# A change to a kernel

A Trainium2 kernel in raw Bass. Each change is traced through the code before it is run; then its result is given, and at the end why.

## The inputs

From the reference program:

~~~python
D_MODEL = 1024
BATCH = 1
SEQ = 256
DEPTH = 1
HEAD_DIM = 64
N_HEADS_MOBA = 8
N_HEADS_SB = 8
MOBA_WIDTH = N_HEADS_MOBA * HEAD_DIM
SB_WIDTH = N_HEADS_SB * HEAD_DIM
N_BRANCHES = 2
IN_WIDTH = 3 * MOBA_WIDTH + 3 * SB_WIDTH + N_BRANCHES * D_MODEL
MOBA_BLOCK = 256
MOBA_TOPK = 3
MOBA_Q_CHUNK = 16
SB_Q_BLOCK = 128
D_FF = 2816
CONV_WIDTH = 3
REL_BUCKETS = 32
REL_MAX_DIST = 128
NORM_EPS = 1e-6
NEG_INF = -1e30
DEPTH_2 = 2
GRID_W = 64
CTX_LEN = 256
EPS = 1e-6
A_WIDTH = D_MODEL // 2
A_CONV_W = 31
B_GROUPS = 4
B_WIDTH = D_MODEL // 2
B_GROUP_DIM = B_WIDTH // B_GROUPS
C_WIDTH = D_MODEL // 2
C_CONV_W = 3
N_Q_HEADS = (D_MODEL // 2) // HEAD_DIM
N_KV_HEADS = max(N_Q_HEADS // 4, 1)
Q_GROUP = N_Q_HEADS // N_KV_HEADS
ATT_WIDTH = N_Q_HEADS * HEAD_DIM
KV_WIDTH = N_KV_HEADS * HEAD_DIM
WINDOW = 128
BLOCK = 128
ROPE_BASE = 10000.0
NEG_INF_2 = -1e30
EVEN_IN = 3 * A_WIDTH + 2 * B_WIDTH
EVEN_MIX = A_WIDTH + B_WIDTH
ODD_MIX = C_WIDTH + ATT_WIDTH
def setup_inputs(seed=0):
    out = dict(first_inputs(seed))
    for name, value in second_inputs(seed + 1).items():
        if name != "x":
            out[name + "_2"] = value
    return out
def setup_inputs(seed=0):
    import zlib
    import numpy as np
    out = dict(_drawn_inputs(seed))
    spreads = {}
    factors = {'b_conv': 4.628,
     'ctx_2': 16.248,
     'c_ctx_2': 7.575,
     'e_norm_2': 8.0,
     'e_b_mod_2': 5.238,
     'e_a_conv_b_2': 8.0,
     'e_a_ln_g_2': 8.0,
     'e_a_ln_b_2': 8.0,
     'e_a_pw_b_2': 8.0,
     'o_norm_2': 7.673,
     'o_b_mod_2': 3.637,
     'o_sink_2': 8.0,
     'final_norm_2': 8.43}
    for name, (base, spread) in spreads.items():
        noise = np.random.default_rng([zlib.crc32(name.encode()), seed]).standard_normal(out[name].shape)
        drawn = base * np.exp(spread * noise) if base else spread * noise
        out[name] = __import__('jax').numpy.asarray(drawn.astype(out[name].dtype))
    for name, factor in factors.items():
        out[name] = (out[name] * factor).astype(out[name].dtype)
    return out
~~~

## The kernel

This version passes the check below. Parts that the changes do not touch are left out, as marked.

~~~python
import numpy as np
from contextlib import ExitStack
import concourse.bass as bass
from concourse import mybir
F32 = mybir.dt.float32
F32R = mybir.dt.float32r
BF16 = mybir.dt.bfloat16
ALU = mybir.AluOpType
ACT = mybir.ActivationFunctionType
AX_X = mybir.AxisListType.X
P = 128
T = 256
D = 1024
KT = D // P
HD = 64
NH = 8
FF_STEPS = 11
CHUNK = 2048
RAW = 4
SPL = 3
EPS = 1e-6
NEG = -1e30
BIG = 3.0e38
QK = 0.125
LIN_QKV, LIN_GATE, LIN_BR, LIN_OUT, LIN_FFN = 0, 12, 20, 24, 28
LIN_EIN = LIN_FFN + 3 * FF_STEPS
LIN_PW = LIN_EIN + 10
LIN_EOUT = LIN_PW + 1
LIN_OIN = LIN_EOUT + 4
LIN_OOUT = LIN_OIN + 13
N_LIN = LIN_OOUT + 4
OIN_CHUNK = {u: c for c, u in enumerate((0, 1, 2, 4, 5, 7, 8, 10, 12, 14))}
MOD_FIRST = 8
N_MOD = 48
LIN_OPEN = 1
ADA_SC_M, ADA_SH_M, ADA_GT_M, ADA_SH_F, ADA_SC_F, ADA_GT_F = 0, 4, 8, 12, 16, 20
E_SC, E_SH, E_GT, O_SC, O_SH, O_GT = 24, 28, 32, 36, 40, 44
CONV_W = 31
CONV_VECTOR = {2: [(0, 0, 13)], 3: [(0, 13, 25)], 4: [(0, 25, 31), (2, 0, 4)], 5: [(2, 4, 16)], 6: [(2, 16, 28)],
               7: [(2, 28, 31), (3, 0, 14)], 8: [(3, 14, 31)]}
CONV_SCALAR = {2: [(1, 0, 7)], 3: [(1, 7, 14)], 4: [(1, 14, 21)], 5: [(1, 21, 28)], 6: [(1, 28, 31), (3, 0, 6)],
               7: [(3, 6, 17)], 8: [(3, 17, 28)], 9: [(3, 28, 31)]}
PRODS = 3
def stream_order():
    order = [("lin", 0)] + [("mod", m) for m in range(MOD_FIRST)]
    m = MOD_FIRST
    for j in range(LIN_BR + 2):
# ... lines 48 to 66 left out
ORDER = stream_order()
RAW_OF_LIN = [0] * N_LIN
RAW_OF_MOD = [0] * N_MOD
for _r, (_kind, _n) in enumerate(ORDER):
    (RAW_OF_LIN if _kind == "lin" else RAW_OF_MOD)[_n] = _r
VEC_SIZES = [("mod_bias", 4 * N_MOD), ("g_mix", 8), ("g_ffn", 8), ("g_final", 8),
# ... lines 73 to 75 left out
VEC = {}
# ... lines 77 to 80 left out
N_VEC = _at
# ... lines 82 to 86 left out
def mod_col(m, t, v):
    return 4 * m + 2 * t + v
def build(nc, xs_d, cond_d, vec_d, rel_d, w_d, fw_d, c0_d, c1_d, c2_d, c3_d, diff_d, out_d):
    ctx = ExitStack()
    with ctx:
        def sb(name, shape, dt=F32):
            return ctx.enter_context(nc.sbuf_tensor(name, shape, dt))
        sems = {}
        def sem(name):
            if name not in sems:
                sems[name] = ctx.enter_context(nc.semaphore(name))
            return sems[name]
# ... lines 99 to 103 left out
        g_hi = sb("g_hi", [P, 2, T], F32R)
        g_lo = sb("g_lo", [P, 2, T], F32R)
# ... lines 106 to 115 left out
        arena = sb("arena", [P, 10496])
        att = sb("att", [P, 7 * 384])
        rstd = sb("rstd", [P, 2 * T])
        bank = [ctx.enter_context(nc.psum_tensor(f"bank{i}", [P, 512], F32)) for i in range(4)]
        wide = ctx.enter_context(nc.psum_tensor("wide", [P, 4, 512], F32))
# ... lines 121 to 128 left out
        TREV = 3
# ... lines 130 to 137 left out
        cv = arena[:, 3072:3584].rearrange("p (t n) -> p t n", n=T)
# ... lines 139 to 144 left out
        UW = T + 30
# ... lines 146 to 168 left out
        def col(name, i):
            return vec[:, bass.ds(VEC[name] + i, 1)]
        def modc(m, t, v=0):
            return modv[:, mod_col(m, t, v):mod_col(m, t, v) + 1]
        def shift_col(base, k, v=0):
            return modc(base + k // 2, k % 2, v)
        def conv_part(t, k, engine):
            acc, src = conv[:, t, :].rearrange("p (s n) -> p s n", s=2), u_pad[:, t, :, k:k + T]
            if t == 3:
                s = 0 if engine == "vector" else 1
                acc, src = acc[:, s, :], src[:, s, :]
            return acc, src
        def mod_row(base, v):
            return modv[:, 4 * base:4 * base + 16].rearrange("p (k v) -> p k v", v=2)[:, :, v]
        class Steps:
            def __init__(self, eng, name):
                self.eng, self.sem, self.base, self.off = eng, sem(name), 0, 0
            def mark(self, ins):
                self.base += 1
                ins.then_inc(self.sem, 1)
            def value(self):
                return self.off + self.base
            def wait(self):
                self.eng.wait_ge(self.sem, self.value())
            def enter(self, i, per):
                self.off, self.per, self.start = i * per, per, self.base
            def leave(self, count):
                assert self.base - self.start == self.per, (self.base, self.start, self.per)
                self.base = self.start + self.per * count
                self.off = 0
        NORMS = {"mix": (0, 0, 0, (ADA_SH_M, 0), 0), "even_ctx": (1, 1, 24, (E_SH, 1), 24),
# ... lines 200 to 202 left out
        def square_tmp(name):
            return gain_sq if name == "odd_ctx" else norm_tmp
        def squares_before(n):
            return KT * (n + (n > 3))
        block = ctx.enter_context(nc.Block())
        @block.sync
        def _(sp):
            def load(r, slot, freed=None):
                if freed is not None:
                    sp.wait_ge(sem("lo_done" if freed[0] == "lin" else "mod_done"), freed[1] + 1)
                src = w_d[bass.ds(r, 1), :, :].rearrange("a p n -> (a p) n")
                sp.dma_start(raw[:, slot, :], src).then_inc(sem(f"arrived{slot}"), 16)
# ... lines 215 to 232 left out
                sp.dma_start(out_d[:, 4 * half:4 * half + 4, :], xs[:, 4 * half:4 * half + 4, 0:T]).then_inc(sem("stored"), 16)
            sp.wait_ge(sem("stored"), 32)
        @block.gpsimd
        def _(pool):
            pool.memset(zeros[:, :], 0.0).then_inc(sem("zeros_set"), 1)
            for h in range(NH):
                pool.wait_ge(sem("sb_ln"), h + 1)
                pool.wait_ge(sem("sb_relu"), h + 1)
                nc.gpsimd.tensor_tensor(sb_r, sb_r, sb_t, ALU.add).then_inc(sem("sb_sum"), 1)
                pool.wait_ge(sem("sb_sum"), h + 1)
                nc.gpsimd.tensor_tensor(sb_r, sb_r, past, ALU.mult).then_inc(sem("sb_kept"), 1)
            def product(c):
                pool.wait_ge(sem("gelu_done"), c + 1)
                pool.wait_ge(sem("value_conv"), c + 1)
                nc.gpsimd.tensor_tensor(cv, cv, cg, ALU.mult).then_inc(sem("ffn_mult"), 1)
            product(0)
            with pool.Fori(0, FF_STEPS - 1) as i:
                product(i + 1)
            pool.wait_ge(sem("ffn_down_evac"), 8)
            pool.memset(u_pad[:, :, :, 0:15], 0.0).then_inc(sem("pads_set"), 1)
            pool.memset(u_pad[:, :, :, 15 + T:UW], 0.0).then_inc(sem("pads_set"), 1)
            n = 0
            for t in (1, 3):
                pool.wait_ge(sem("conv_opened"), 1 if t == 1 else 2)
                for k in range(1, CONV_W):
                    acc, _ = conv_part(t, k, "scalar")
                    pool.wait_ge(sem("prod_ready"), n + 1)
                    if n:
                        pool.wait_ge(sem("prod_used"), n)
                    prod = conv_prod[n % PRODS]
                    prod = prod.rearrange("p (s n) -> p s n", s=2) if t == 1 else prod[:, 0:T]
                    nc.gpsimd.tensor_tensor(acc, acc, prod, ALU.add).then_inc(sem("prod_used"), 1)
                    n += 1
            for g in range(4):
                pool.wait_ge(sem("y_b_raw"), g + 1)
                pool.wait_ge(sem("ein_evac"), 10)
                nc.gpsimd.tensor_tensor(y_b[:, g, :], y_b[:, g, :], sgate[:, 4 + g, :], ALU.mult).then_inc(sem("y_b"), 1)
        @block.scalar
        def _(act):
# ... lines 272 to 278 left out
            def split(j, slot=None, rslot=None, arrived=None):
                if isinstance(j, int):
                    if j >= N_LIN:
                        return
                    r = RAW_OF_LIN[j]
                    slot, rslot, arrived = j % SPL, r % RAW, 16 * (r // RAW + 1)
                act.wait_ge(sem(f"arrived{rslot}"), arrived)
                if not isinstance(j, int) or j >= SPL:
                    act.wait_ge(sem("lin_done"), LIN_OPEN + j - (SPL - 1))
                nc.scalar.copy(w_hi[:, slot, :], raw[:, rslot, :]).then_inc(sem("hi_done"), 1)
            preloads = []
            def preload(func):
                preloads.append(func)
                c = 39 + len(preloads)
                me.mark(nc.scalar.activation(small[:, c:c + 1], eps_col, func))
            def squares(name, ready):
                n, s = NORMS[name][:2]
                preload(ACT.Ln)
                for k in range(KT):
                    for sname, v in ready(k):
                        act.wait_ge(sem(sname), v)
                    nc.scalar.activation(square_tmp(name)[:, k, :], xs[:, k, s * T:(s + 1) * T],
                                         ACT.Square).then_inc(sem("squares"), 1)
            def rstd_of(name):
                n, s = NORMS[name][:2]
                act.wait_ge(sem("sumsq"), n + 1)
                out = rstd[:, s * T:(s + 1) * T]
                me.mark(nc.scalar.activation(out, bank[2 + s][:, s * T:(s + 1) * T], ACT.Ln, bias=EPS_AP, scale=1.0 / D))
                me.wait()
                nc.scalar.activation(out, out, ACT.Exp, scale=-0.5).then_inc(sem("rstd_ready"), 1)
            def shift_hi(name):
                n, s, _, (sh, v), before = NORMS[name]
                for k in range(KT):
                    act.wait_ge(sem("normed"), before + k + 1)
                    nc.scalar.activation(h_hi[:, k, s * T:(s + 1) * T], norm_tmp[:, k, :], ACT.Identity,
                                         bias=shift_col(sh, k, v), scale=1.0).then_inc(sem("norm_hi"), 1)
            eps_col = small[:, 63:64]
            eps2_col = small[:, 59:60]
            EPS_AP = eps_col
# ... lines 318 to 325 left out
            def load_trev(h):
                act.dma_start(trev[:, h % TREV, :], bass.AP(diff_d.tensor, 384 * h, [[1, P], [1, T]])
                              ).then_inc(sem(f"trev_loaded{h % TREV}"), 16)
# ... lines 329 to 336 left out
            with act.Fori(0, 2) as i:
                for n in range(6):
                    j = 6 * i + n
                    r_ahead = MOD_FIRST + 4 * ((n + 2) // 3) + (n + 2) % 3
                    split(j + 2, (n + 2) % SPL, r_ahead % RAW, 32 * i + 16 * (r_ahead // RAW + 1))
                    act.wait_ge(sem("lin_done"), LIN_OPEN + j + 1)
                    nc.scalar.copy(proj[:, bass.ds(j, 1), :].rearrange("p a n -> p (a n)"),
                                   bank[n % 2][:, :]).then_inc(sem("proj_evac"), 1)
# ... lines 345 to 390 left out
                    act.wait_ge(sem("lin_done"), LIN_OPEN + j + 1)
# ... lines 392 to 419 left out
            def conv_first(which, dst, c):
                for t in range(2):
                    tile = 2 * c + t + (22 if which else 0)
                    nc.scalar.activation(dst[:, t, :], bank[which][:, t * T:(t + 1) * T], ACT.Identity,
                                         bias=col("b_conv", tile), scale=col("w_conv", 88 + tile)).then_inc(sem("tap2"), 1)
            split(LIN_FFN + 2)
            act.wait_ge(sem("lin_done"), LIN_OPEN + LIN_FFN + 1)
            conv_first(0, cv, 0)
            split(LIN_FFN + 3)
            act.wait_ge(sem("lin_done"), LIN_OPEN + LIN_FFN + 2)
# ... lines 430 to 433 left out
            nc.scalar.copy(g_hi[:, :, :], cv).then_inc(sem("g_hi_done"), 1)
# ... lines 435 to 438 left out
                act.wait_ge(sem("lin_done"), LIN_OPEN + j + 1)
                act.wait_ge(sem("g_lo_done"), i + 1)
                conv_first(0, cv, i + 1)
                split(j + 3, (j0 + 3) % SPL, (r0 + 4) % RAW, 16 * i + 16 * ((r0 + 4) // RAW + 1))
                act.wait_ge(sem("lin_done"), LIN_OPEN + j + 2)
# ... lines 444 to 448 left out
                act.wait_ge(sem("lin_done"), LIN_OPEN + j + 3)
                nc.scalar.copy(g_hi[:, :, :], cv).then_inc(sem("g_hi_done"), 1)
# ... lines 451 to 470 left out
            def chunk_banks(i):
                b = 2 * (i % 2)
                return wide[:, b:b + 2, :]
            def fourier_evac(g):
                for s in range(2):
                    act.wait_ge(sem("four_a"), 2 * g + s + 1)
                    if g:
                        act.wait_ge(sem("four_b"), g)
                    nc.scalar.copy(four[s], bank[2 * s][:, :]).then_inc(sem("four_ready"), 1)
            def fourier_out(g):
                act.wait_ge(sem("four_b"), g + 1)
                nc.scalar.copy(y_b[:, g, :], bank[1][:, :]).then_inc(sem("y_b_raw"), 1)
            n_prod = 0
            for i in range(10):
                split(LIN_EIN + i + 2)
                for t, k0, k1 in CONV_SCALAR.get(i, ()):
                    act.wait_ge(sem("glu_done"), 1 if t == 1 else 2)
                    act.wait_ge(sem("pads_set"), 2)
                    for k in range(k0, k1):
# ... lines 490 to 500 left out
                        n_prod += 1
                act.wait_ge(sem("lin_done"), LIN_OPEN + LIN_EIN + i + 1)
                src = chunk_banks(i)
                if i < 4 and i % 2 == 0:
# ... lines 505 to 540 left out
            for t in range(4):
                act.wait_ge(sem("y_a"), t + 1)
                nc.scalar.copy(h_hi[:, 4 + t, :], ln_tmp[:, t, :]).then_inc(sem("y_hi"), 1)
            act.wait_ge(sem("lin_done"), LIN_OPEN + LIN_PW + 1)
            for t in range(4):
                act.wait_ge(sem("y_b"), t + 1)
# ... lines 547 to 557 left out
            for i in range(3):
                j = LIN_OIN + i
                split(j + 2)
                act.wait_ge(sem("lin_done"), LIN_OPEN + j + 1)
                if i < 2:
                    nc.scalar.copy(q_raw[:, 512 * i:512 * (i + 1)], wide[:, i, :]).then_inc(sem("q_raw"), 1)
# ... lines 564 to 567 left out
            def window_pt(u):
                act.wait_ge(sem("wt_done"), u + 1)
                if u >= 2:
                    act.wait_ge(sem("wpv_done"), u - 1)
                nc.scalar.copy(w_pt[u % 2], bank[2 + u % 2][:, :]).then_inc(sem("wpt_ready"), 1)
            for u in range(18):
# ... lines 574 to 582 left out
                                         accum_out=small[:, 32 + 2 * (u % 2):33 + 2 * (u % 2)]).then_inc(sem("wexp"), 1)
                    t, b = (u // 2) % 4, u // 8
                    nc.scalar.activation(small[:, 33 + 2 * (u % 2):34 + 2 * (u % 2)], nb, ACT.Exp, scale=1.0,
                                         bias=col("sink", t + 4 * b)).then_inc(sem("wexp"), 1)
                if c is not None:
                    act.wait_ge(sem("lin_done"), LIN_OPEN + LIN_OIN + 3 + c + 1)
                    src = wide[:, c % 2, :].rearrange("p (t n) -> p t n", n=T)
                    if c < 4 and c % 2 == 0:
                        nc.scalar.copy(ccx[:, c:c + 2, 1:1 + T], src).then_inc(sem("oin_evac"), 1)
                    elif c in (4, 5):
                        nc.scalar.copy(cb[:, 2 * c - 8:2 * c - 6, :], src).then_inc(sem("oin_evac"), 1)
                    elif c >= 6:
                        nc.scalar.copy(cg_ag[:, 2 * (c - 6):2 * (c - 6) + 2, :], src).then_inc(sem("oin_evac"), 1)
                if 1 <= u < 17:
                    window_pt(u - 1)
            for half in range(2):
                g = cg_ag[:, 4 * half:4 * half + 4, :]
                nc.scalar.activation(g, g, ACT.Silu).then_inc(sem("silu_gates"), 1)
            act.wait_ge(sem("y_c"), 1)
            nc.scalar.copy(h_hi[:, 0:4, 0:T], y_c).then_inc(sem("yo_hi"), 1)
            act.wait_ge(sem("y_d"), 1)
            nc.scalar.copy(h_hi[:, 4:8, 0:T], rot_tmp.rearrange("p (t n) -> p t n", n=T)).then_inc(sem("yo_hi"), 1)
            for i in range(4):
                split(LIN_OOUT + i + 2)
            squares("last", lambda k: [("oout_evac", k + 1)])
            rstd_of("last")
        @block.vector
        def _(dve):
            me = Steps(dve, "dve_steps")
            def mod(m, rslot, arrived, j, slot, both=None):
                if both is None:
# ... lines 614 to 618 left out
                if not isinstance(j, int) or j >= SPL:
                    dve.wait_ge(sem("lin_done"), LIN_OPEN + j - (SPL - 1))
                if not isinstance(m, int) or m:
                    dve.wait_ge(sem("mod_done"), m)
# ... lines 623 to 631 left out
            def mods_before(j):
                r, mods = RAW_OF_LIN[j] - 1, []
                while r > MOD_FIRST and ORDER[r][0] == "mod":
                    mods.insert(0, ORDER[r][1])
                    r -= 1
                return mods
            def mod_static(m, j):
                r = RAW_OF_MOD[m]
                mod(m, r % RAW, 16 * (r // RAW + 1), j, j % SPL)
            def split(j, slot=None, rslot=None, mod_before=None, done=0):
                if isinstance(j, int):
                    if j >= N_LIN:
                        return
                    slot, rslot = j % SPL, RAW_OF_LIN[j] % RAW
                if isinstance(j, int):
                    for mod_before in mods_before(j)[done:]:
                        mod_static(mod_before, j)
                    mod_before = (mods_before(j) or [None])[-1]
                if mod_before is not None:
                    dve.wait_ge(sem("mod_done"), mod_before + 1)
                dve.wait_ge(sem("hi_done"), j + 1)
                nc.vector.tensor_tensor(w_lo[:, slot, :], raw[:, rslot, :], w_hi[:, slot, :].bitcast(F32),
                                        ALU.subtract).then_inc(sem("lo_done"), 1)
            def coefficients(at, gain, scale_cols):
                nc.vector.scalar_tensor_tensor(coef[:, at:at + 8], scale_cols, 1.0, vec[:, VEC[gain]:VEC[gain] + 8],
                                               ALU.add, ALU.mult).then_inc(sem("coef_ready"), 1)
            batches = []
            def mod_bias(m0, m1):
                one = m0 < E_SC or m0 >= O_GT
                dve.wait_ge(sem("mod_done"), m1)
                a, b = 4 * m0, 4 * m1
                dst, bias = modv[:, a:b], vec[:, VEC["mod_bias"] + a:VEC["mod_bias"] + b]
                if one:
                    dst, bias = (z.rearrange("p (c v) -> p c v", v=2)[:, :, 0] for z in (dst, bias))
                nc.vector.tensor_tensor(dst, dst, bias, ALU.add).then_inc(sem("mod_biased"), 1)
                batches.append(m1)
                dve.wait_ge(sem("mod_biased"), len(batches))
            def norm(name, coefs_before, scale=None, rstd_of=None):
# ... lines 670 to 674 left out
                for k in range(KT + 2):
# ... lines 676 to 679 left out
                    if k >= 2:
                        dve.wait_ge(sem("norm_hi"), before + k - 1)
                        nc.vector.scalar_tensor_tensor(h_lo[:, k - 2, s * T:(s + 1) * T], norm_tmp[:, k - 2, :],
                                                       shift_col(sh, k - 2, v),
                                                       h_hi[:, k - 2, s * T:(s + 1) * T].bitcast(F32),
                                                       ALU.add, ALU.subtract).then_inc(sem("norm_lo"), 1)
            nc.vector.memset(rel[32:33, :], 1.0).then_inc(sem("rel_one"), 1)
            nc.vector.memset(small[:, 59:60], EPS * EPS).then_inc(sem("eps_set"), 1)
# ... lines 688 to 706 left out
            for h in range(NH + 1):
# ... lines 708 to 721 left out
                if h >= 3 and h % 2:
                    pair = (h - 3) // 2
                    dve.wait_ge(sem("att_hi"), pair + 1)
                    nc.vector.tensor_tensor(h_lo[:, pair::4, T:2 * T], wide[:, 3, :].rearrange("p (a n) -> p a n", a=2),
                                            h_hi[:, pair::4, T:2 * T].bitcast(F32), ALU.subtract).then_inc(sem("att_lo"), 1)
                if h == NH:
                    break
# ... lines 729 to 739 left out
            nc.vector.tensor_tensor(h_lo[:, 3::4, T:2 * T], wide[:, 3, :].rearrange("p (a n) -> p a n", a=2),
                                    h_hi[:, 3::4, T:2 * T].bitcast(F32), ALU.subtract).then_inc(sem("att_lo"), 1)
            mod_bias(8, 20)
            coefficients(8, "g_ffn", mod_row(ADA_SC_F, 0))
            for i in range(4):
                split(LIN_BR + i + 2)
                n, two = i // 2, i % 2
                dve.wait_ge(sem("lin_done"), LIN_OPEN + LIN_BR + i + 1)
                if i == 0:
                    dve.wait_ge(sem("gates_ready"), 1)
# ... lines 750 to 754 left out
                else:
# ... lines 756 to 761 left out
                    nc.vector.tensor_tensor(h_lo[:, 4 * n:4 * n + 4, 0:T], m.rearrange("p (k n) -> p k n", n=T),
                                            h_hi[:, 4 * n:4 * n + 4, 0:T].bitcast(F32),
                                            ALU.subtract).then_inc(sem("mixed_lo"), 1)
            for i in range(4):
                split(LIN_OUT + i + 2)
                dve.wait_ge(sem("lin_done"), LIN_OPEN + LIN_OUT + i + 1)
                for t in range(2):
                    k = 2 * i + t
                    nc.vector.scalar_tensor_tensor(xs[:, k, 0:T], bank[i % 2][:, t * T:(t + 1) * T], shift_col(ADA_GT_M, k),
                                                   xs[:, k, 0:T], ALU.mult, ALU.add).then_inc(sem("out_evac"), 1)
            norm("ffn", 2)
            def conv_taps(which, dst, c, first):
                dve.wait_ge(sem("tap2"), 4 * c + 2 * which + 2)
                for t in range(2):
                    tile = 2 * c + t + (22 if which else 0)
                    me.mark(nc.vector.scalar_tensor_tensor(dst[:, t, 1:T], bank[which][:, t * T:(t + 1) * T - 1],
                                                           col("w_conv", 44 + tile), dst[:, t, 1:T], ALU.mult, ALU.add))
                me.wait()
                for t in range(2):
                    tile = 2 * c + t + (22 if which else 0)
                    ins = nc.vector.scalar_tensor_tensor(dst[:, t, 2:T], bank[which][:, t * T:(t + 1) * T - 2],
                                                         col("w_conv", tile), dst[:, t, 2:T], ALU.mult, ALU.add)
                    if t == 0:
                        me.mark(ins)
                ins.then_inc(sem("gate_conv" if which else "value_conv"), 1)
            def product_lo(c):
                dve.wait_ge(sem("g_hi_done"), c + 1)
                nc.vector.tensor_tensor(g_lo[:, :, :], cv, g_hi[:, :, :].bitcast(F32), ALU.subtract).then_inc(sem("g_lo_done"), 1)
            split(LIN_FFN + 2)
            conv_taps(0, cv, 0, True)
            split(LIN_FFN + 3)
            conv_taps(1, cg, 0, True)
            product_lo(0)
            j0, r0 = LIN_FFN + 2, RAW_OF_LIN[LIN_FFN + 2]
            with dve.Fori(0, FF_STEPS - 1) as i:
                me.enter(i, 7)
                j = 3 * i + j0
                mod(i + E_SH + 1, (r0 + 2) % RAW, 16 * i + 16 * ((r0 + 2) // RAW + 1), j + 2, (j0 + 2) % SPL, True)
                split(j + 2, (j0 + 2) % SPL, (r0 + 3) % RAW, i + E_SH + 1)
                conv_taps(0, cv, i + 1, False)
                split(j + 3, (j0 + 3) % SPL, (r0 + 4) % RAW)
                conv_taps(1, cg, i + 1, False)
                split(j + 4, (j0 + 4) % SPL, (r0 + 5) % RAW)
                product_lo(i + 1)
            me.leave(FF_STEPS - 1)
            mod_bias(20, 24)
            mod_bias(24, 36)
            coefficients(16, "e_norm", mod_row(E_SC, 0))
            coefficients(24, "e_norm", mod_row(E_SC, 1))
            split(LIN_EIN + 1)
            dve.wait_ge(sem("coef_ready"), 3)
            nc.vector.tensor_tensor(coef[:, 16:24], coef[:, 16:24], vec[:, VEC["g_final"]:VEC["g_final"] + 8],
                                    ALU.mult).then_inc(sem("coef_ready"), 1)
            for k in range(KT):
                if k % 2 == 0:
                    if k < 6:
                        dve.wait_ge(sem("down_bank"), k // 2 + 1)
                    else:
                        dve.wait_ge(sem("lin_done"), LIN_OPEN + LIN_EIN)
                nc.vector.scalar_tensor_tensor(xs[:, k, 0:T], wide[:, k // 2, (k % 2) * T:(k % 2 + 1) * T],
                                               shift_col(ADA_GT_F, k), xs[:, k, 0:T], ALU.mult,
# ... lines 823 to 859 left out
            for t in range(6):
                if t < 4:
                    nc.vector.tensor_tensor(conv[:, t, :], conv[:, t, :], rstd[:, :], ALU.mult).then_inc(sem("ln_scaled"), 1)
                if t >= 2:
                    dve.wait_ge(sem("u_hi"), t - 1)
                    nc.vector.tensor_tensor(h_lo[:, t - 2, :], conv[:, t - 2, :], h_hi[:, t - 2, :].bitcast(F32),
                                            ALU.subtract).then_inc(sem("u_lo"), 1)
            for t in range(4):
                if t < 3:
                    dve.wait_ge(sem("pw_tile"), t + 1)
                else:
                    dve.wait_ge(sem("lin_done"), LIN_OPEN + LIN_PW + 1)
                nc.vector.scalar_tensor_tensor(ln_tmp[:, t, :], wide[:, t, :], col("pw_b", t), sgate[:, t, :],
                                               ALU.add, ALU.mult).then_inc(sem("y_a"), 1)
                dve.wait_ge(sem("y_hi"), t + 1)
                nc.vector.tensor_tensor(h_lo[:, 4 + t, :], ln_tmp[:, t, :], h_hi[:, 4 + t, :].bitcast(F32),
                                        ALU.subtract).then_inc(sem("y_lo"), 1)
            for t in range(4):
                dve.wait_ge(sem("y_hi"), 5 + t)
                nc.vector.tensor_tensor(h_lo[:, t, :], y_b[:, t, :], h_hi[:, t, :].bitcast(F32),
                                        ALU.subtract).then_inc(sem("y_lo"), 1)
            split(LIN_PW + 2)
            for i in range(4):
                split(LIN_EOUT + i + 2)
                dve.wait_ge(sem("lin_done"), LIN_OPEN + LIN_EOUT + i + 1)
                for t in range(2):
                    for s in range(2):
# ... lines 887 to 917 left out
            for u in range(16):
# ... lines 919 to 927 left out
                if c in (1, 3):
                    dve.wait_ge(sem("lin_done"), LIN_OPEN + LIN_OIN + 3 + c + 1)
                    dve.wait_ge(sem("oin_evac"), c // 2 + 1)
                    dst = ccx[:, c - 1:c + 1, 1:1 + T]
                    nc.vector.tensor_tensor(dst, dst, wide[:, 1, :].rearrange("p (t n) -> p t n", n=T),
                                            ALU.mult).then_inc(sem("ccx_done"), 1)
# ... lines 934 to 943 left out
                    dve.wait_ge(sem("ccx_done"), 2)
# ... lines 945 to 952 left out
                    dve.wait_ge(sem("oin_evac"), 4)
                    me.mark(nc.vector.tensor_tensor(y_c, y_c, cb, ALU.mult))
            dve.wait_ge(sem("silu_gates"), 1)
            me.wait()
            nc.vector.tensor_tensor(y_c, y_c, cg_ag[:, 0:4, :], ALU.mult).then_inc(sem("y_c"), 1)
            dve.wait_ge(sem("silu_gates"), 2)
# ... lines 959 to 968 left out
                dve.wait_ge(sem("lin_done"), LIN_OPEN + LIN_OOUT + i + 1)
# ... lines 970 to 978 left out
        def _(pe):
            mm = nc.tensor.matmul
            ident, ones = c0[:, 0:P], c0[:, P:2 * P]
            def triple(out, w, x, start, stop, skip=False):
                for n, (a, b) in enumerate(((0, 0), (0, 1), (1, 0))):
                    last = mm(out, w[a], x[b], start=start and n == 0, stop=stop and n == 2, skip_group_check=skip)
                return last
            def whl(slot, a, n):
                return w_hi[:, slot, a:a + n], w_lo[:, slot, a:a + n]
            def hhl(k, a, n):
                return h_hi[:, k, a:a + n], h_lo[:, k, a:a + n]
            def features(j, slot, outs, a, n, order=None, ready=None):
                pe.wait_ge(sem("lo_done"), j + 1)
                order = order or [(k, k) for k in range(KT)]
                for m in range(2):
                    for i, (k, hk) in enumerate(order):
                        if ready and m == 0:
                            ready(hk)
                        last = triple(outs[m], whl(slot, 256 * k + P * m, P), hhl(hk, a, n), i == 0, i == KT - 1)
                last.then_inc(sem("lin_done"), 1)
            def tokens(j, slot, outs, a):
                pe.wait_ge(sem("lo_done"), j + 1)
                for m in range(2):
                    for k in range(KT):
                        last = triple(outs[m], hhl(k, a + P * m, P), whl(slot, 256 * k, 256), k == 0, k == KT - 1)
                last.then_inc(sem("lin_done"), 1)
            def halves(b):
                return b[:, 0:T], b[:, T:2 * T]
            def sum_squares(name):
                n, s = NORMS[name][:2]
                if n and s == 0:
                    pe.wait_ge(sem("rstd_ready"), n)
                for k in range(KT):
                    pe.wait_ge(sem("squares"), squares_before(n) + k + 1)
                    last = mm(bank[2 + s][:, s * T:(s + 1) * T], ones, square_tmp(name)[:, k, :], start=(k == 0), stop=(k == KT - 1))
                    if n == 0 and k == 0:
                        last.then_inc(sem("lin_done"), LIN_OPEN)
                last.then_inc(sem("sumsq"), 1)
            def tile_ready(name):
                return lambda k: pe.wait_ge(sem("norm_lo"), NORMS[name][4] + k + 1)
            pe.wait_ge(sem("rel_loaded"), 32)
            pe.wait_ge(sem("rel_one"), 1)
# ... lines 1021 to 1023 left out
            def qkv_step(i, n):
                j = 6 * i + n
                if not isinstance(i, int) or j >= 2:
                    pe.wait_ge(sem("proj_evac"), j - 1)
                if n < 4:
                    features(j, n % SPL, halves(bank[n % 2]), 0, T, ready=tile_ready("mix") if j == 0 else None)
                else:
                    tokens(j, n % SPL, halves(bank[n % 2]), 0)
# ... lines 1032 to 1034 left out
            def q_of(h, branch, a, b):
                t, p0 = h // 2, HD * (h % 2)
                return proj[p0:p0 + HD, 6 * branch + t // 2, (t % 2) * T + a:(t % 2) * T + b]
            def k_of(h, branch, a, b):
                t, p0 = h // 2, HD * (h % 2)
                return proj[p0:p0 + HD, 6 * branch + 2 + t // 2, (t % 2) * T + a:(t % 2) * T + b]
            def v_of(h, branch, m):
                return proj[:, 6 * branch + 4 + h // 4, m * T + (h % 4) * HD:m * T + (h % 4 + 1) * HD]
            def weighted_values(h):
                pe.wait_ge(sem("pt_ready"), h + 1)
                pe.wait_ge(sem("aw_ready"), h + 1)
                if h >= 2 and h % 2 == 0:
                    pe.wait_ge(sem("att_lo"), h // 2)
                p0 = HD * (h % 2)
                for branch, w in ((0, pt[h % 2]), (1, aw)):
                    c = branch * T
                    mm(wide[p0:p0 + HD, 3, c:c + T], v_of(h, branch, 0), w[:, 0:T], start=True, stop=False)
                    last = mm(wide[p0:p0 + HD, 3, c + P:c + T], v_of(h, branch, 1), w[:, T:T + P], start=False, stop=True)
                last.then_inc(sem("pv_done"), 1)
            pe.wait_ge(sem("proj_evac"), 12)
            pe.wait_ge(sem("c1_loaded"), 16)
            def transposed_probs(h):
                pe.wait_ge(sem("prob_ready"), h + 1)
                if h:
                    pe.wait_ge(sem("pt_ready"), h)
                nc.tensor.transpose(wide[:, 1, 0:128], prob[:, 0:128], ident)
                nc.tensor.transpose(wide[:, 1, 128:256], prob[:, 128:256], ident)
                nc.tensor.transpose(wide[:, 1, 256:384], prob[:, 256:384], ident).then_inc(sem("pt_done"), 1)
            def stick_exponents(h):
                pe.wait_ge(sem("sb_kept"), h + 1)
                if h:
                    pe.wait_ge(sem("sb_min"), h)
                e = bank[2]
                mm(e[:, 0:256], k_of(h, 1, 0, 128), q_of(h, 1, 0, 256), start=True, stop=False)
                mm(e[:, 0:256], tri8, sb_r[:, 0:256], start=False, stop=False)
                mm(e[:, 128:256], all8, sb_r[:, 256:384], start=False, stop=True)
                mm(e[:, 256:384], k_of(h, 1, 128, 256), q_of(h, 1, 128, 256), start=True, stop=False)
                mm(e[:, 256:384], tri8, sb_r[:, 256:384], start=False, stop=True).then_inc(sem("e_done"), 1)
# ... lines 1073 to 1094 left out
                    weighted_values(h - 1)
            for i in range(4):
                j = LIN_BR + i
                pe.wait_ge(sem("lo_done"), j + 1)
                if i == 0:
                    pe.wait_ge(sem("att_lo"), 4)
                if i == 2:
                    sum_squares("even_ctx")
                if i >= 2:
                    pe.wait_ge(sem("br_evac"), i - 1)
                for m in range(4):
                    out = wide[:, 2 * (i % 2) + m // 2, (m % 2) * T:(m % 2 + 1) * T]
                    for k in range(4):
                        last = triple(out, whl(j % SPL, 512 * k + P * m, P), hhl(4 * (i % 2) + k, T, T), k == 0, k == 3)
                last.then_inc(sem("lin_done"), 1)
            pe.wait_ge(sem("mixed_lo"), 2)
            pe.wait_ge(sem("gate_evac"), 8)
            for i in range(4):
                j = LIN_OUT + i
                if i >= 2:
                    pe.wait_ge(sem("out_evac"), 2 * (i - 1))
                features(j, j % SPL, halves(bank[i % 2]), 0, T)
            sum_squares("ffn")
            pe.wait_ge(sem("zeros_set"), 1)
            for b in range(4):
                mm(wide[:, b, :], zeros[:, 0:P], zeros[:, :], start=True, stop=False, skip_group_check=True)
            def down(j, slot, c):
                pe.wait_ge(sem("lo_done"), j + 1)
                pe.wait_ge(sem("g_lo_done"), c + 1)
                for k in range(2):
                    for m in range(KT):
                        last = triple(wide[:, m // 2, (m % 2) * T:(m % 2 + 1) * T], whl(slot, 1024 * k + P * m, P),
                                      (g_hi[:, k, :], g_lo[:, k, :]), False, True, skip=True)
                last.then_inc(sem("lin_done"), 1)
            features(LIN_FFN, LIN_FFN % SPL, halves(bank[0]), 0, T, ready=tile_ready("ffn"))
            features(LIN_FFN + 1, (LIN_FFN + 1) % SPL, halves(bank[1]), 0, T)
            j0, r0 = LIN_FFN + 2, RAW_OF_LIN[LIN_FFN + 2]
# ... lines 1132 to 1138 left out
            j = LIN_EIN - 1
            pe.wait_ge(sem("lo_done"), j + 1)
            pe.wait_ge(sem("g_lo_done"), FF_STEPS)
            for m in range(KT):
                for k in range(2):
                    last = triple(wide[:, m // 2, (m % 2) * T:(m % 2 + 1) * T], whl(j % SPL, 1024 * k + P * m, P),
                                  (g_hi[:, k, :], g_lo[:, k, :]), False, True, skip=True)
                if m % 2:
                    last.then_inc(sem("down_bank" if m < KT - 1 else "lin_done"), 1)
            for k in range(KT):
                pe.wait_ge(sem("squares"), squares_before(3) + 2 * k + 2)
# ... lines 1150 to 1155 left out
            def fourier_a(g):
                if g:
                    pe.wait_ge(sem("four_ready"), 2 * g)
                else:
                    pe.wait_ge(sem("fold_ready"), 2)
                    pe.wait_ge(sem("ein_evac"), 6)
                for s in range(2):
                    for lt in range(2):
                        last = mm(bank[2 * s][:, lt * T:(lt + 1) * T], b_val[:, g, s * T + lt * P:s * T + (lt + 1) * P],
                                  fold[:, g, :, :].rearrange("p c n -> p (c n)"), start=True, stop=True)
                    last.then_inc(sem("four_a"), 1)
            def fourier_b(g):
                pe.wait_ge(sem("four_ready"), 2 * g + 2)
                if g:
                    pe.wait_ge(sem("y_b_raw"), g)
                for s in range(2):
                    for q, (part, table) in enumerate(((0, cos_l), (1, sin_l))):
                        for lt in range(2):
                            last = mm(bank[1][:, s * T:(s + 1) * T], four[s][:, lt * T + part * P:lt * T + (part + 1) * P],
                                      table[:, lt, :], start=(q == 0 and lt == 0), stop=(q == 1 and lt == 1))
                last.then_inc(sem("four_b"), 1)
            for i in range(10):
# ... lines 1178 to 1183 left out
                else:
                    pe.wait_ge(sem("lo_done"), j + 1)
                    for s, ready in enumerate((tile_ready("even_x"), tile_ready("even_ctx"))):
                        for m in range(2):
                            for k in range(KT):
                                if m == 0:
                                    ready(k)
                                last = triple(wide[:, m, s * T:(s + 1) * T], whl(j % SPL, 256 * k + P * m, P),
                                              hhl(k, s * T, T), k == 0, k == KT - 1)
                    last.then_inc(sem("lin_done"), 1)
                if i >= 7:
                    fourier_b(i - 7)
# ... lines 1196 to 1209 left out
            last.then_inc(sem("ln_sumsq"), 1)
            pe.wait_ge(sem("lo_done"), LIN_PW + 1)
            pe.wait_ge(sem("ein_evac"), 10)
            for m in range(4):
                for k in range(4):
                    if m == 0:
                        pe.wait_ge(sem("u_lo"), k + 1)
                    last = triple(wide[:, m, :], whl(LIN_PW % SPL, 512 * k + P * m, P), hhl(k, 0, 2 * T), k == 0, k == 3)
                last.then_inc(sem("pw_tile" if m < 3 else "lin_done"), 1)
            for i in range(4):
                j = LIN_EOUT + i
# ... lines 1221 to 1223 left out
                features(j, j % SPL, (wide[:, b, :], wide[:, b + 1, :]), 0, 2 * T, [(k, (k + 4) % KT) for k in range(KT)],
                         None if i else lambda hk: pe.wait_ge(sem("y_lo"), (hk + 4) % KT + 1))
            sum_squares("odd_x")
            sum_squares("odd_ctx")
# ... lines 1228 to 1230 left out
            j = LIN_OIN + 2
            pe.wait_ge(sem("lo_done"), j + 1)
            for s in range(2):
                for k in range(KT):
                    if s:
                        tile_ready("odd_ctx")(k)
                    triple(wide[:, 2, s * T:(s + 1) * T], whl(j % SPL, 256 * k, P), hhl(k, s * T, T), k == 0, k == KT - 1)
                for tt in range(2 * s, 2 * s + 2):
                    for k in range(KT):
                        last = triple(wide[:, 3, tt * P:(tt + 1) * P], hhl(k, tt * P, P), whl(j % SPL, 256 * k + P, P),
                                      k == 0, k == KT - 1)
            last.then_inc(sem("lin_done"), 1)
            pe.wait_ge(sem("q_raw"), 3)
            pe.wait_ge(sem("rstd_ready"), 6)
            pe.wait_ge(sem("c3_loaded"), 16)
            mm(bank[0][:, :], swap, q_raw[:, 0:512], start=True, stop=True)
            mm(bank[1][:, :], swap, q_raw[:, 512:1024], start=True, stop=True)
            mm(bank[2][:, 0:T], swap, k_raw, start=True, stop=True).then_inc(sem("rot_done"), 1)
            def odd_chunk(c):
                if c is None:
                    return
                if c >= 2:
                    n = c - 2
                    if n < 4 and n % 2:
                        pe.wait_ge(sem("ccx_done"), n // 2 + 1)
                    else:
                        pe.wait_ge(sem("oin_evac"), n // 2 + 1 if n < 4 else n - 1)
                j = LIN_OIN + 3 + c
                features(j, j % SPL, halves(wide[:, c % 2, :]), 0, T)
            odd_chunk(0)
            pe.wait_ge(sem("roped"), 2)
            pe.wait_ge(sem("kv_evac"), 2)
            def unit(u):
                return (u // 2) % 4, u // 8, u % 2
            for u in range(18):
                if u < 16:
                    t, b, qt = unit(u)
                    p0 = HD * b
                    if u >= 2:
                        pe.wait_ge(sem("wexp"), 2 * (u - 1) - 1)
                    keys = slice(P, 2 * P) if qt == 0 else slice(0, P)
                    mm(bank[u % 2][:, :], q_rot[p0:p0 + HD, t, qt * P:(qt + 1) * P], k_all[p0:p0 + HD, :],
                       start=True, stop=False)
                    mm(bank[u % 2][:, keys], ident, band[:, qt * P:(qt + 1) * P], start=False,
                       stop=True).then_inc(sem("ws_done"), 1)
                if u:
                    odd_chunk(OIN_CHUNK.get(u))
                if 1 <= u < 17:
                    v = u - 1
                    pe.wait_ge(sem("wprob_ready"), v + 1)
                    if v >= 2:
                        pe.wait_ge(sem("wpt_ready"), v - 1)
                    for k in range(4):
                        last = nc.tensor.transpose(bank[2 + v % 2][:, k * P:(k + 1) * P],
                                                   w_prob[v % 2][:, k * P:(k + 1) * P], ident)
                    last.then_inc(sem("wt_done"), 1)
                if u >= 2:
                    v = u - 2
                    t, b, qt = unit(v)
                    pe.wait_ge(sem("wpt_ready"), v + 1)
                    out = wide[HD * b:HD * (b + 1), 2 + t // 2, (t % 2) * T + qt * P:(t % 2) * T + (qt + 1) * P]
                    for k in range(4):
# ... lines 1293 to 1295 left out
            for i in range(4):
# ... lines 1297 to 1299 left out
                features(j, j % SPL, halves(bank[i % 2]), 0, T,
                         ready=None if i else lambda k: pe.wait_ge(sem("yo_lo"), k // 4 + 1))
            sum_squares("last")
def shape_constants():
# ... lines 1304 to 1343 left out
def k8(w):
    n = w.shape[1] // 256
    return list(w.reshape(8, P, n, 256).transpose(2, 1, 0, 3).reshape(n, P, CHUNK))
def transposed(w):
    n = w.shape[1] // 256
    return list(w.T.reshape(n, 2, P, 1024).transpose(0, 2, 1, 3).reshape(n, P, CHUNK))
def k4(w):
    n = w.shape[1] // 512
    return list(w.reshape(4, P, n, 512).transpose(2, 1, 0, 3).reshape(n, P, CHUNK))
def k2(w):
    n = w.shape[0] // 256
    return list(w.reshape(n, 2, P, 1024).transpose(0, 2, 1, 3).reshape(n, P, CHUNK))
def tiles(v):
    return v.reshape(-1, P).T
def rows(m):
    return np.concatenate([tiles(r) for r in m], 1)
def kernel(**inputs):
# ... lines 1361 to 1422 left out
    aps = [nc.dram_tensor("in_" + k, v.shape, F32, kind="ExternalInput").ap() for k, v in arrays.items()]
    diff = nc.dram_tensor("diff", (8, 384), F32).ap()
    out = nc.dram_tensor("out", (P, KT, T), F32, kind="ExternalOutput").ap()
# ... lines 1426 to 1429 left out
~~~

## The check

Each version is built for the chip and then run in the instruction-level simulator with its race detector on. The run must end, and the outputs must be finite and agree with the reference within bounds. A version can fail by a data race, a semaphore race, a deadlock, NaN or inf, wrong values, a read of memory that it has not written, or a refusal by the build. The simulator fills memory that was never written with NaN and refuses most reads of bytes that still belong to an earlier tile. The race detector takes semaphore waits and drains, with what follows from them, as order. Queue order serves between TensorE's matmuls and transposes, except in the row-tile case below; on another engine it does not order a compute instruction's write after an earlier compute instruction's read, whatever the distance. It also counts as data races, when nothing orders them, two engines on one PSUM bank and 32-partition quadrant, reads included; two matmuls from different row tiles of one tiling mode into one bank and quadrant; and two Pool instructions in which different Q7 cores both read or both write the same 16 partitions, the cores being counted from each operand's start partition. A wait on an engine's compute instruction covers its earlier compute instructions. Most reads of SBUF or PSUM bytes last written under another tensor's name are refused, padding included.

## Change 1, to the kernel above

~~~diff
--- before.py
+++ after.py
@@ -29,7 +29,8 @@
 LIN_OIN = LIN_EOUT + 4
 LIN_OOUT = LIN_OIN + 13
 N_LIN = LIN_OOUT + 4
-OIN_CHUNK = {u: c for c, u in enumerate((0, 1, 2, 4, 5, 7, 8, 10, 12, 14))}
+OIN_PARTS = {u: [(u, 0), (u, 1)] if u < 4 else [(4 + (u - 4) // 2, u % 2)] for u in range(16)}
+OIN_CHUNK = {u: parts[-1][0] for u, parts in OIN_PARTS.items() if parts[-1][1] == 1}
 MOD_FIRST = 8
 N_MOD = 48
 LIN_OPEN = 1
@@ -245,6 +246,8 @@
                 pool.wait_ge(sem("gelu_done"), c + 1)
                 pool.wait_ge(sem("value_conv"), c + 1)
                 nc.gpsimd.tensor_tensor(cv, cv, cg, ALU.mult).then_inc(sem("ffn_mult"), 1)
+                pool.wait_ge(sem("g_hi_done"), c + 1)
+                nc.gpsimd.tensor_tensor(g_lo[:, :, :], cv, g_hi[:, :, :].bitcast(F32), ALU.subtract).then_inc(sem("g_lo_done"), 1)
             product(0)
             with pool.Fori(0, FF_STEPS - 1) as i:
                 product(i + 1)
@@ -784,14 +787,10 @@
                     if t == 0:
                         me.mark(ins)
                 ins.then_inc(sem("gate_conv" if which else "value_conv"), 1)
-            def product_lo(c):
-                dve.wait_ge(sem("g_hi_done"), c + 1)
-                nc.vector.tensor_tensor(g_lo[:, :, :], cv, g_hi[:, :, :].bitcast(F32), ALU.subtract).then_inc(sem("g_lo_done"), 1)
             split(LIN_FFN + 2)
             conv_taps(0, cv, 0, True)
             split(LIN_FFN + 3)
             conv_taps(1, cg, 0, True)
-            product_lo(0)
             j0, r0 = LIN_FFN + 2, RAW_OF_LIN[LIN_FFN + 2]
             with dve.Fori(0, FF_STEPS - 1) as i:
                 me.enter(i, 7)
@@ -802,7 +801,6 @@
                 split(j + 3, (j0 + 3) % SPL, (r0 + 4) % RAW)
                 conv_taps(1, cg, i + 1, False)
                 split(j + 4, (j0 + 4) % SPL, (r0 + 5) % RAW)
-                product_lo(i + 1)
             me.leave(FF_STEPS - 1)
             mod_bias(20, 24)
             mod_bias(24, 36)
@@ -1107,13 +1105,13 @@
                     for k in range(4):
                         last = triple(out, whl(j % SPL, 512 * k + P * m, P), hhl(4 * (i % 2) + k, T, T), k == 0, k == 3)
                 last.then_inc(sem("lin_done"), 1)
-            pe.wait_ge(sem("mixed_lo"), 2)
             pe.wait_ge(sem("gate_evac"), 8)
             for i in range(4):
                 j = LIN_OUT + i
                 if i >= 2:
                     pe.wait_ge(sem("out_evac"), 2 * (i - 1))
-                features(j, j % SPL, halves(bank[i % 2]), 0, T)
+                features(j, j % SPL, halves(bank[i % 2]), 0, T,
+                         ready=None if i else lambda k: pe.wait_ge(sem("mixed_lo"), k // 4 + 1))
             sum_squares("ffn")
             pe.wait_ge(sem("zeros_set"), 1)
             for b in range(4):
@@ -1246,18 +1244,23 @@
             mm(bank[0][:, :], swap, q_raw[:, 0:512], start=True, stop=True)
             mm(bank[1][:, :], swap, q_raw[:, 512:1024], start=True, stop=True)
             mm(bank[2][:, 0:T], swap, k_raw, start=True, stop=True).then_inc(sem("rot_done"), 1)
-            def odd_chunk(c):
-                if c is None:
-                    return
-                if c >= 2:
+            def odd_part(c, m):
+                j = LIN_OIN + 3 + c
+                if m == 0:
+                    pe.wait_ge(sem("lo_done"), j + 1)
                     n = c - 2
-                    if n < 4 and n % 2:
-                        pe.wait_ge(sem("ccx_done"), n // 2 + 1)
-                    else:
-                        pe.wait_ge(sem("oin_evac"), n // 2 + 1 if n < 4 else n - 1)
-                j = LIN_OIN + 3 + c
-                features(j, j % SPL, halves(wide[:, c % 2, :]), 0, T)
-            odd_chunk(0)
+                    if n >= 0:
+                        if n < 4 and n % 2:
+                            pe.wait_ge(sem("ccx_done"), n // 2 + 1)
+                        else:
+                            pe.wait_ge(sem("oin_evac"), n // 2 + 1 if n < 4 else n - 1)
+                for k in range(KT):
+                    last = triple(wide[:, c % 2, m * T:(m + 1) * T], whl(j % SPL, 256 * k + P * m, P), hhl(k, 0, T),
+                                  k == 0, k == KT - 1)
+                if m:
+                    last.then_inc(sem("lin_done"), 1)
+            for c, m in OIN_PARTS[0]:
+                odd_part(c, m)
             pe.wait_ge(sem("roped"), 2)
             pe.wait_ge(sem("kv_evac"), 2)
             def unit(u):
@@ -1274,7 +1277,8 @@
                     mm(bank[u % 2][:, keys], ident, band[:, qt * P:(qt + 1) * P], start=False,
                        stop=True).then_inc(sem("ws_done"), 1)
                 if u:
-                    odd_chunk(OIN_CHUNK.get(u))
+                    for c, m in OIN_PARTS.get(u, ()):
+                        odd_part(c, m)
                 if 1 <= u < 17:
                     v = u - 1
                     pe.wait_ge(sem("wprob_ready"), v + 1)
~~~

### Trace

1. The diff, hunk by hunk.
 - Constants: `OIN_PARTS` is new and `OIN_CHUNK` is derived from it. This moves the unit `u` at which ACT and DVE handle some of the odd-input chunks.
 - Pool `product(c)`: adds a wait on `g_hi_done` and a subtract `cv - g_hi` into `g_lo`, incrementing `g_lo_done`.
 - DVE: `product_lo` and its two call sites go, with their `g_hi_done` waits.
 - PE, LIN_OUT: the blanket `mixed_lo` 2 wait becomes waits per k at i = 0, bank[0].
 - PE, `odd_chunk` becomes `odd_part(c, m)`, halves of `wide[:, c % 2, :]`; the call sites follow.

2. Tables. For u = 0..3 the parts are (u,0),(u,1). u=4 gives (4,0), 5 gives (4,1), 6 gives (5,0), 7 gives (5,1), and so on to 14 (9,0) and 15 (9,1). All ten chunks appear once with m in order 0, 1. `OIN_CHUNK` is {0:0, 1:1, 2:2, 3:3, 5:4, 7:5, 9:6, 11:7, 13:8, 15:9}. The old map ended chunks at 0, 1, 2, 4, 5, 7, 8, 10, 12, 14. ACT loops over 18 units and DVE over 16, so u=15 is reached by both.

3. Pool's new subtract, inputs. Does it read `cv` after Pool's own in-place multiply has landed? Nothing on Pool waits for `ffn_mult` directly. The wait is `g_hi_done` at c+1, which follows ACT's `nc.scalar.copy(g_hi[:, :, :], cv)`. ACT's wait for the multiply lies in lines 430 to 433 and 444 to 448, left out. The old DVE subtract read `cv` behind exactly that `g_hi_done`, so it had to receive the multiply by that route; the same chain now orders Pool against itself. All operands start at partition 0, so each Q7 core stays on its own 16 partitions. All of it is SBUF, which Pool can reach.

4. Subtract, output. Is `g_lo` free? At c=0 nobody has read it. At c=i+1, ACT's copy follows `act.wait_ge(sem("lin_done"), LIN_OPEN + j + 3)`. With j = 3i + LIN_FFN + 2, that covers linears up to LIN_FFN + 3i + 4. The stream is value, gate, then (value, gate, down) repeating, with the last down at LIN_EIN-1 = LIN_FFN+32. So i=0 covers linear +4, down of chunk 0; i=4 covers +16, down 4; i=9 covers +31, down 9. PE's reads of the old `g_lo` and `g_hi` are done before Pool overwrites.

5. Reuse of `cv` and `g_hi` afterwards. ACT waits `act.wait_ge(sem("g_lo_done"), i + 1)` before `conv_first(0, cv, i + 1)`, so Pool's read of `cv` for chunk i has ended. Its `g_hi` copy comes later in the same trip, behind the same wait. DVE's taps write `cv` only after `tap2` at 4c+2, incremented by that ACT code. Pool's next multiply waits `value_conv`, which follows the taps. Closed for WAR and WAW. Counts: Pool posts 1 + 10 = 11, and the final down waits `FF_STEPS` = 11. Pool is now the only incrementer of `g_lo_done`.

6. What did `g_lo_done` from DVE cover that Pool's does not? A DVE increment covered earlier DVE work: taps, `split`, `mod`. Pool's covers `value_conv` directly, and gate taps through `gelu_done`, whose ACT code must read the finished `cg` (left-out lines). The loss is DVE's `split(j + 4)`. PE waits `lo_done` itself in `down` and `features`. ACT's overwrite of a `w_hi` slot waits `lin_done` at LIN_OPEN+j-2, which PE posts after `lo_done` of the slot's former owner. PSUM: could ACT's `conv_first` read bank[0] beside DVE's taps of chunk i? Those finish before `value_conv`, which Pool waited on ahead of `g_lo_done`. Bank[1] goes likewise through `gate_conv` and the gelu.

7. What did DVE's removed `g_hi_done` wait protect? Later DVE writes: taps are behind `tap2`; `split` is behind `hi_done`; `xs` updates are behind `down_bank` or `lin_done`, and PE posts those after `g_lo_done` 11. `mod` is partly left out, but its visible waits are `lin_done` and `mod_done`, and nothing printed ties it to `g_lo`, `cv` or `g_hi`. `me.enter(i, 7)`: the taps mark 3 + 3 and `product_lo` marked none, so 7 is untouched.

8. Cycle in the FFN? Pool waits ACT's copy; ACT's copy at i+1 waits down(i); down(i) waits `g_lo_done` i+1, from Pool's earlier trip. ACT's next value conv waits that too. Pool's next multiply is behind the subtract but needs nothing earlier than it. No cycle, and DVE now waits for less.

9. Pool writing F32R. `g_lo` is F32R and the second input is a bitcast to F32, as on DVE. Pool already runs `tensor_tensor` add and mult in fp32. The Trainium skill says ordinary Pool elementwise work computes in fp32, so the difference is the same; it does not say whether F32R is refused as a Pool output. No printed line decides it, so it remains a small residue.

10. `mixed_lo`. At i=0, m=0, k=0 waits for 1, and k=4 for 2; m=1 follows. DVE posts 1 after `h_lo[:, 0:4, 0:T]` and 2 after `h_lo[:, 4:8, 0:T]`, each reading the matching `h_hi` it waited for. So every operand is ready. While PE runs k=0..3, ACT and DVE may still work on tiles 4..7, disjoint bytes. Bank[0]: could an earlier reader still be on it? The BR outputs go to `wide`, and `even_ctx` sums go to bank[3]; `gate_evac` 8 and `att_lo` 4 remain as waits, and `mixed_lo` 1 precedes the first matmul. The remaining DVE mixing reads `wide`. No conflict in the printed lines. BR linears 2 and 3 are already issued on PE, so `mixed_lo` 2 does not depend on the waiting matmul.

11. Odd parts, bank reuse. Part m=0 takes the wait. Chunk 2 at u=2: `oin_evac` 1, chunk 0. Chunk 3 at u=3: `ccx_done` 1, DVE at u=1. Chunk 4 at u=4: `oin_evac` 2, chunk 2 at ACT u=2. Chunk 5 at u=6: `ccx_done` 2, DVE u=3. Chunk 6 at u=8: `oin_evac` 3, chunk 4 at u=5. Chunk 9 at u=14: `oin_evac` 6, chunk 7 at u=11. Every provider sits in an earlier unit.

12. Accumulation with two open halves. The m=1 start clears the bank's written bits, not data, as the Trainium skill's PSUM page says, and m=0 had already stopped. Between them PE writes bank[1], bank[3] and wide[2..3], never wide[c % 2]. The evacuations wait `lin_done`, posted once, after m=1. That also holds the weight slot across the two units.

13. Cycles through the splits. DVE's and ACT's split lines in these loops are left out; keyed by `c` with the usual two-ahead, chunk 5 is split at u=3 and needed at u=6, chunk 3 at u=1 and needed at u=3, chunk 9 at u=11 and needed at u=14. The split at chunk c needs chunk c-1 done, an earlier unit. ACT's evacuation at u waits a chunk that PE finishes in the same u before the transposes that `window_pt(u - 1)` needs. DVE's c=3 at u=3 wants `oin_evac` 2, from ACT's u=2.

14. Lines 934 to 952 may be keyed by u. Chunks 0..5 finish no later than before (5 still at 7), and the `y_c` chain waits `ccx_done` 2 and `oin_evac` 4 explicitly, so an early position there gains no new danger. Later `h_hi` overwrites follow ACT's own `lin_done` wait on chunk 9 at u=15.

15. Weighing: no fault was found. The riskiest new access is Pool's write of `g_lo` over bytes that PE read in the previous down. It is closed by ACT's `LIN_OPEN + j + 3` wait before `g_hi_done`. The residue is F32R on Pool and unit-keyed lines not shown. The forecast is that the version passes.

Verdict before the run: it passes the check (chance of passing: 85 in 100).

### Result

The version failed with a data race.

~~~text
RaceCondition: Single-core race (core 0)
READ(arena) without proper synchronization with prior op WRITE(arena) which is Activation instruction #566, but this READ is only synchronized with Activation instructions through #565.
Prior Instruction I-1717 : ACT TensorCopy wait:S[lin_done]>=90 out=[dt.float32@arena_set+8256:[[10496, 128], [1, 512]]] in=[dt.float32@wide_set+512:[[2048, 128], [1, 512]]]  update:S[oin_evac]++1
Current Instruction I-1725 : ACT Activation out=[dt.float32@arena_set+7744:[[10496, 128], [1, 1024]]] in=[dt.float32@arena_set+7744:[[10496, 128], [1, 1024]], 0, 1, 0] func=ActivationFunctionType.Silu  update:S[silu_gates]++1
~~~

## Trying a fix

ACT's Silu reads `cg_ag` without a wait covering ACT #566, the copy of the `wide` bank 1 half pair. That copy's wait, `lin_done` 90, is 1 + 76 + 3 + 9 + 1, so it is chunk 9. It writes arena 8256..8767, inside the read 7744..8767, which is half 1. `OIN_CHUNK` moved chunk 9 from u=14 to u=15. At u=14 the copy preceded unit 15's exponentials, and `wt_done` 16 in `window_pt(15)` likely returned them to ACT through DVE. At u=15 it follows them. #565 is likely unit 15's sink exponential. ACT queue order does not cover the copy. The Silus need all gate copies: chunks 0, 2, 4 to 9 make `oin_evac` 8. One wait before both halves covers chunks 6 to 9 and keeps the new schedule.

~~~diff
--- before.py
+++ after.py
@@ -599,4 +599,5 @@
                 if 1 <= u < 17:
                     window_pt(u - 1)
+            act.wait_ge(sem("oin_evac"), 8)
             for half in range(2):
                 g = cg_ag[:, 4 * half:4 * half + 4, :]
~~~

All eight printed `oin_evac` increments are ACT copies already issued before the loop, so the new wait can be met, and none is left uncounted to race. Both Silus then follow every write of `cg_ag`. The wait adds no dependency on DVE or PE beyond those copies. The remaining risk is a later fault resting on the moved chunk 9 in the left-out final `y_d` or output lines; `lin_done` 90 already guards the `h_hi` overwrites, so a pass is likely. Chance of passing: 88 in 100.

The patched version passed the check.

The run confirms that one wait for `oin_evac` 8 is enough in the simulator; the patched version was not run on a chip. It cures the fault and keeps the change. Half 0 needs only chunks 6 and 7, count 6, so for half 0 alone the wait counts more than is needed. The identity of #565 agrees with the printed order, in which the sink exponential stands directly before the chunk copy. The return through DVE rests on left-out lines.

## Why change 1 failed

The rule comes from the check: waits give order, and ACT's queue does not. No wait is printed on the Silu itself. Before the change the cover was incidental: the last copy stood ahead of the `wexp` instructions of its next unit, and a wait on an engine's compute instruction covers its earlier compute instructions, so the likely chain `wexp`, `wprob_ready`, `wt_done` carried it back to ACT (DVE's link is left out).

Neither version was run on a chip. The Trainium skill's VectorE page gives measured stale same-engine reads between consecutive instructions, and one intervening DVE op removed them. Here two window copies and the half 0 Silu intervene on ACT, so that measurement does not show that the failing version would read stale data on a chip.

The trace in hindsight. Step 2 saw that u=15 is reached by ACT, and step 11 followed ACT's copies only as far as PE's reuse of `wide`. No step visited their consumer, `nc.scalar.activation(g, g, ACT.Silu)`. Step 14 treated the move of chunk 9 to u=15 as a matter of left-out lines and `h_hi` alone.

The printed code shows the gap. In ACT's loop the chunk copy stands after the `wexp` line. After it, only `window_pt(14)` at u=15 and `window_pt(15)` at u=16 are printed with waits, and neither `wt_done` 15 nor `wt_done` 16 is seen to descend from the copy. Nothing printed in the failing version waits for `oin_evac` 8.

Step 15's "no fault was found" falls with this. The counts in steps 4, 5 and 11 recount correctly. The Pool subtract in F32R, left open in step 9, also stands in the patched version, so build and simulator accept it.

To carry over. When a change moves an instruction later, follow the bytes it writes to each later access of them. Include accesses on the same engine, unless TensorE's queue order serves. Check that some wait or drain ahead of each access covers the moved instruction itself, or a later compute instruction on its engine, rather than only one before it.
